# A change to a kernel

A Trainium2 kernel in raw Bass. Each change is traced through the code before it is run; then its result is given, and at the end why.

## The inputs

From the reference program:

~~~python
D_MODEL = 1024
BATCH = 1
SEQ = 256
DEPTH = 2
N_MIXERS = 2
N_SSM_LAYERS = (DEPTH + 1) // 2
N_ATT_LAYERS = DEPTH // 2
SSM_WIDTH = D_MODEL // 2
SSM_CH = 16
SSM_GROUPS = SSM_WIDTH // SSM_CH
SSM_STATE = 64
DT_MIN, DT_MAX = 1e-3, 1e-1
HEAD_DIM = 64
N_HEADS = D_MODEL // HEAD_DIM
N_KV_HEADS = N_HEADS // 4
KV_GROUP = N_HEADS // N_KV_HEADS
IDX_HEADS = max(4, D_MODEL // 128)
IDX_DIM = 64
TOPK_MAX = 256
Q_BLOCK = 128
ROPE_THETA = 10000.0
ATT_SPLITS = (N_HEADS * HEAD_DIM, N_KV_HEADS * HEAD_DIM, N_KV_HEADS * HEAD_DIM,
              IDX_HEADS * IDX_DIM, IDX_DIM, IDX_HEADS)
ATT_IN_COLS = sum(ATT_SPLITS)
D_FF = 4 * D_MODEL
NORM_EPS = 1e-6
DEPTH_2 = 1
SSD_EXPAND = 2
D_INNER = SSD_EXPAND * D_MODEL
SSD_HEAD_DIM = 64
SSD_HEADS = D_INNER // SSD_HEAD_DIM
SSD_GROUPS = 8
D_STATE = 128
SSD_CONV = 4
SSD_CHUNK = 128
SSD_CONV_DIM = D_INNER + 2 * SSD_GROUPS * D_STATE
SSD_NORM_GROUP = D_INNER // SSD_GROUPS
ATTN_WINDOWS = (128, 512, 2048)
ATTN_BLOCK = 128
def setup_inputs(seed=0):
    out = dict(first_inputs(seed))
    for name, value in second_inputs(seed + 1).items():
        if name != "x":
            out[name + "_2"] = value
    return out
def setup_inputs(seed=0):
    import zlib
    import numpy as np
    out = dict(_drawn_inputs(seed))
    spreads = {}
    factors = {'ssm_lam_re': 49.958,
     'norm1_g_2': 2.832,
     'ssd_conv_b_2': 8.0,
     'd_skip_2': 21.654,
     'ssd_norm_g_2': 4.318,
     'q_norm_g_2': 8.0,
     'k_norm_g_2': 8.0,
     'norm2_g_2': 3.214,
     'ffn_conv_b_2': 8.0}
    for name, (base, spread) in spreads.items():
        noise = np.random.default_rng([zlib.crc32(name.encode()), seed]).standard_normal(out[name].shape)
        drawn = base * np.exp(spread * noise) if base else spread * noise
        out[name] = __import__('jax').numpy.asarray(drawn.astype(out[name].dtype))
    for name, factor in factors.items():
        out[name] = (out[name] * factor).astype(out[name].dtype)
    return out
~~~

## The kernel

This version passes the check below. Parts that the changes do not touch are left out, as marked.

~~~python
import concourse.bass as bass
from concourse import mybir
from contextlib import ExitStack
import numpy as np
F32 = mybir.dt.float32
F32R = mybir.dt.float32r
BF16 = mybir.dt.bfloat16
I32 = mybir.dt.int32
ALU = mybir.AluOpType
ACT = mybir.ActivationFunctionType
AXIS = mybir.AxisListType
P = 128
SEQ = 256
TB = SEQ // P
D = 1024
KD = D // P
EPS = 1e-6
# ... lines 18 to 24 left out
NH, NKV, HD, IH, TOPK = 16, 4, 64, 8, 64
# ... lines 26 to 36 left out
AW = 3 * 8 * 64
# ... lines 38 to 42 left out
C_ID, C_UU, C_GT, C_NEGT, C_CAUS, C_DIL, C_COS, C_SIN, C_SEL, C_PAR = (
# ... lines 44 to 46 left out
R_CB, R_FB, R_SN, R_QG, R_KG = 0, 32, 76, 92, 93
# ... lines 48 to 50 left out
JOBS2 = [(2 * pr + hh, tb) for pr in range(4) for tb in range(TB) for hh in range(2)]
G_WX, G_WB, G_WC, G_BX, G_BB, G_BC, G_NG, G_D, G_DT, G_A, G_NB, G_END = 0, 8, 12, 16, 18, 19, 20, 22, 24, 32, 40, 52
N_S5, N_LATE = 9, 12
P_ATT, P_B2, P_SSD, P_WOUT2 = 37, 82, 111, 143
# ... lines 55 to 71 left out
    def link(self, ins):
        ins.then_inc(self.sem, 1)
        self.n += 1
        self.eng.wait_ge(self.sem, self.off + self.n)
# ... lines 76 to 81 left out
def build(nc, ins, out):
    ctx = ExitStack()
    with ctx:
# ... lines 85 to 87 left out
        def S(name):
            if name not in sems:
                sems[name] = ctx.enter_context(nc.semaphore(name))
            return sems[name]
        raw = sb("raw", [P, 2, 2, 1024])
        HI = sb("HI", [P, 4, 2048], F32R)
        LO = sb("LO", [P, 4, 2048], F32R)
        XH = sb("XH", [P, KD, SEQ], F32R)
        XL = sb("XL", [P, KD, SEQ], F32R)
        HH = sb("HH", [P, 2, 2, SEQ], F32R)
        HL = sb("HL", [P, 2, 2, SEQ], F32R)
        OH = HH[:, :, :, :].rearrange("p a b t -> p (a b) t")
        OL = HL[:, :, :, :].rearrange("p a b t -> p (a b) t")
# ... lines 101 to 108 left out
        gpost = sb("gpost", [P, D])
        gpre = sb("gpre", [P, D])
        half = sb("half", [P, 24])
# ... lines 112 to 120 left out
        acc = ctx.enter_context(nc.psum_tensor("acc", [P, TB, D], F32))
        wk = ctx.enter_context(nc.psum_tensor("wk", [P, 4, 512], F32))
        accf = acc[:, :, :].rearrange("p a n -> p (a n)")
        def carve(at, *shape):
            n = int(np.prod(shape))
            v = arena[:, at:at + n]
            if len(shape) == 2:
                return v.rearrange("p (a b) -> p a b", a=shape[0])
            if len(shape) == 3:
                return v.rearrange("p (a b c) -> p a b c", a=shape[0], b=shape[1])
            return v
        ident = cst[:, C_ID:C_ID + P]
# ... lines 133 to 135 left out
        def pcol(block, r):
            return cols[:, block, r:r + 1]
# ... lines 138 to 175 left out
        left = carve(10128, TB, SEQ)
        keep = carve(10640, TB, SEQ)
        p1 = carve(11152, 3, 512)
        pT1 = carve(12688, 2, 512)
        qk2 = carve(0, TB, AW)
# ... lines 181 to 197 stand in the diff
        xconv = carve(2568, 2, SEQ)
        xtanh = carve(3080, 2, SEQ)
        xsc = carve(3592, 2, 2, SEQ)
        bcpad = carve(4616, 2, 260)
        bconv = carve(5136, 2, SEQ)
# ... lines 203 to 218 left out
        yf = y[:, :, :].rearrange("p b n -> p (b n)")
# ... lines 220 to 232 left out
        def _(sp):
            ring = Ring()
            def load(a, b, shape):
# ... lines 236 to 238 left out
                for part, src in zip("ab", (a, b)):
                    if not first:
                        sp.wait_ge(S(f"lo_{part}"), piece - 1)
                    dst = raw[:, s % 2, "ab".index(part), 0:rows_k * n]
                    sp.dma_start(dst.rearrange("p (k n) -> p k n", n=n), src).then_inc(S(f"loaded_{part}{s % 2}"), 16)
# ... lines 244 to 321 left out
        SMALL = {P_ATT + 8: 8 * ATT_TAIL, P_B2: 8 * SH}
# ... lines 323 to 327 left out
        def low_part(eng, tensor_tensor, ring, part, n):
            s, _, piece = ring.next()
            m = n // 2
            cs = slice(0, m) if part == "a" else slice(m, n)
            eng.wait_ge(S(f"hi_{part}"), piece + 1)
            tensor_tensor(LO[:, s, cs], raw[:, s % 2, "ab".index(part), 0:m], HI[:, s, cs].bitcast(F32),
                          ALU.subtract).then_inc(S(f"lo_{part}"), 1)
        def turn_table(eng, link, i0, i1, at):
            e = e_tab[:, i0:i1]
            eng.tensor_copy(e[:, :, 0, 1:2], sm5[:, 5, i0:i1].unsqueeze(2))
            link(eng.tensor_copy(e[:, :, 1, 1:2], sm5[:, 4, i0:i1].unsqueeze(2)))
            L = 1
            while L < SEQ:
                n = min(L, SEQ - 1 - L)
                er, ei = e[:, :, 0, 1:1 + n], e[:, :, 1, 1:1 + n]
                ur = e[:, :, 0, L:L + 1].to_broadcast([P, i1 - i0, n])
                ui = e[:, :, 1, L:L + 1].to_broadcast([P, i1 - i0, n])
# ... lines 345 to 349 left out
                link(eng.tensor_tensor(nr, nr, tmp, ALU.subtract))
# ... lines 351 to 354 left out
        def _(pool):
            ring = Ring()
            steps = Steps(pool, S("pool_step"))
            G = nc.gpsimd
            nc.gpsimd.memset(ones[:, :], 1.0).then_inc(S("ones_set"), 1)
            steps.link(G.memset(half[:, :], -0.5))
            def row_rstd(e):
                for tb in range(TB):
                    cs = slice(tb, tb + 1)
# ... lines 364 to 373 stand in the diff
            def loop(turns, per, first):
                with pool.Fori(0, turns) as i:
                    ring.enter(i, per)
                    for j in range(4 * per):
# ... lines 378 to 380 left out
            upto(1)
            pool.wait_ge(S("sin5_ready"), 1)
            turn_table(G, steps.link, E_SPLIT, ST, 1536)
            upto(3)
            for i in range(ST):
                b = i % 2
                pool.wait_ge(S("bu_read"), i + 1)
                G.tensor_tensor(rotB[:, b, 0, :], rotB[:, b, 1, :], rotB[:, b, 0, :], ALU.subtract)\
# ... lines 389 to 392 left out
                G.tensor_tensor(prod_im[:, b, 0, :], zz[:, b, 0, :], e_tab[:, i, 1, :], ALU.mult)
                G.tensor_tensor(prod_im[:, b, 1, :], zz[:, b, 1, :], e_tab[:, i, 0, :], ALU.mult)\
                    .then_inc(S("xi5_ready"), 1)
            upto(6)
            row_rstd(1)
            row_rstd(2)
            upto(8)
            upto(5)
            loop(7, 1, 9)
            upto(P_ATT + 1)
            row_rstd(3)
            row_rstd(4)
            upto(P_ATT + 14)
            row_rstd(5)
            row_rstd(6)
            upto(P_ATT + 16)
            loop(7, 1, P_ATT + 17)
# ... lines 410 to 419 stand in the diff
                steps.enter(i, 0)
                for j in range(8):
                    low_part(pool, G.tensor_tensor, ring, "b", 2048)
            ring.leave(3)
            upto(P_WOUT2 + 5)
            row_rstd(9)
            upto(P_WOUT2 + 8)
            loop(9, 1, P_WOUT2 + 9)
            upto(P_WOUT2 + 4 + 43)
        @block.tensor
        def _(pe):
            ring = Ring()
            mm = nc.tensor.matmul
            def arrived():
                s, _, piece = ring.next()
                pe.wait_ge(S("lo_a"), piece + 1)
                pe.wait_ge(S("lo_b"), piece + 1)
                return s
            def used(ins):
                ins.then_inc(S("piece_done"), 1)
            def three(o, lh, ll, rh, rl, start, stop, skip=False):
                mm(o, lh, rh, start=start, stop=False, skip_group_check=skip)
                mm(o, lh, rl, start=False, stop=False, skip_group_check=skip)
                return mm(o, ll, rh, start=False, stop=stop, skip_group_check=skip)
            def ch_major(s, bank, paired=False):
                for j in range(2):
                    for k in range(KD):
                        w = (j * KD + k) * P if paired else k * 256 + j * P
                        last = three(wk[:, bank, j * SEQ:(j + 1) * SEQ], HI[:, s, w:w + P], LO[:, s, w:w + P],
                                     XH[:, k, :], XL[:, k, :], k == 0, k == KD - 1)
                return last
            def tok_major(s, outs, k0, kt, n, start, stop, xh=XH, xl=XL, skip=False):
                for tb in range(TB):
                    for k in range(kt):
                        ts = slice(tb * P, (tb + 1) * P)
                        last = three(outs(tb), xh[:, k0 + k, ts], xl[:, k0 + k, ts], HI[:, s, k * n:(k + 1) * n],
                                     LO[:, s, k * n:(k + 1) * n], start and k == 0, stop and k == kt - 1, skip)
                return last
            def clear_acc():
                for q in range(4):
                    mm(accf[:, q * 512:(q + 1) * 512], zero_bf[:, 0:P], zero_bf[:, :], start=True, stop=False,
                       skip_group_check=True)
            def down(s, tiles, last_group, kt=2):
                for tb in range(TB):
                    ts = slice(tb * P, (tb + 1) * P)
                    for kk in range(kt):
                        xh, xl = tiles(kk)
                        stop = last_group and kk == kt - 1
                        for lhs, w, end in ((xh, HI, False), (xh, LO, False), (xl, HI, stop)):
# ... lines 469 to 611 left out
            for job, (tb, h0, nh) in enumerate(IJOBS):
                if job >= 4:
                    pe.wait_ge(S("rel_read"), job - 3)
                K = P * (tb + 1)
                for b in range(nh):
                    hd = h0 + 2 * b
# ... lines 618 to 621 left out
            def scores1(n):
                tb, h0, nh = JOBS1[n]
                K = P * (tb + 1)
# ... lines 625 to 628 left out
                for b in range(nh):
                    hd = h0 + 2 * b
                    hs = slice(64 * (hd % 2), 64 * (hd % 2) + 64)
                    last = mm(wk[:, n % 4, b * K:(b + 1) * K], qT1[hs, hd // 2, tb * P:(tb + 1) * P],
                              kT1[hs, hd // 4, 0:K], start=True, stop=True)
                last.then_inc(S("s1_psum"), 1)
            def weighted1(n):
# ... lines 636 to 639 left out
                for b in range(4):
                    last = nc.tensor.transpose(accf[:, (n % 2) * 512 + b * P:(n % 2) * 512 + (b + 1) * P],
                                               p1[:, n % 3, b * P:(b + 1) * P], ident)
# ... lines 643 to 646 left out
                for b in range(nh):
                    hd = h0 + 2 * b
                    o = 1024 + (n % 2) * 512 + b * P
                    for kb in range(tb + 1):
                        last = mm(accf[64 * (hd % 2):64 * (hd % 2) + 64, o:o + P],
                                  pj[:, kb, VOFF + (hd // 4) * 64:VOFF + (hd // 4) * 64 + 64],
                                  pT1[:, n % 2, (b * (tb + 1) + kb) * P:(b * (tb + 1) + kb + 1) * P],
                                  start=(kb == 0), stop=(kb == tb))
# ... lines 655 to 663 left out
            for p in range(4):
                s = arrived()
                used(down(s, lambda kk: (XH[:, 2 * p + kk, :], XL[:, 2 * p + kk, :]), p == 3))
            mlp(1)
            norm_transpose(4)
# ... lines 669 to 706 stand in the diff
                if n >= 2:
                    pe.wait_ge(S("s2_read"), n - 1)
                hs = slice(64 * (hd % 2), 64 * (hd % 2) + 64)
                for gi in range(3):
                    o = (n % 2) * 1024 + gi * K
# ... lines 712 to 726 stand in the diff
                elif n == 0:
                    pe.wait_ge(S("cs_read"), 1)
                for b in range(nb):
# ... lines 730 to 750 stand in the diff
            for p in range(2):
                s = arrived()
                used(down(s, lambda kk: (OH[:, 2 * p + kk, :], OL[:, 2 * p + kk, :]), p == 1))
            pe.wait_ge(S("merged_attn"), 1)
            clear_acc()
            def ssd_step(g, par, proj, ssd, fin, first=False):
                gpv = gp[:, 1 - par, :]
                def decay_rows(m):
                    b = m % 2
                    if m >= 2:
                        pe.wait_ge(S("L_read"), g * 4 - 4 + m - 1)
                    elif not first:
                        if m == 0:
                            pe.wait_ge(S("bc_read"), g)
                        elif not (isinstance(g, int) and g < 2):
                            pe.wait_ge(S("y_read"), g - 1)
                    a0 = gpv[:, G_A + m:G_A + m + 1].to_broadcast([P, P])
                    a1 = gpv[:, G_A + 4 + m:G_A + 5 + m].to_broadcast([P, P])
                    mm(wk[:, b, 0:P], id_bf[:, :], neg_bf[:, :], start=True, stop=False, skip_group_check=True)
                    mm(wk[:, b, 2 * P:3 * P], id_bf[:, :], neg_bf[:, :], start=False, stop=False, skip_group_check=True)
# ... lines 771 to 785 stand in the diff
                    for j in range(2):
                        last = mm(wk[:, 3, 0:SEQ], ones[:, :], sq2[:, j, :], start=(j == 0), stop=(j == 1))
                    last.then_inc(S("gn_psum"), 1)
                if ssd:
                    pe.wait_ge(S("xsc_ready"), g)
                    if fin:
                        pe.wait_ge(S("gn_read"), g - 1)
                    for j in range(2):
                        for tb in range(TB):
                            o = tb * 256 + j * P
                            last = nc.tensor.transpose(wk[:, 3, o:o + P], xsc[:, 1 - par, j, tb * P:(tb + 1) * P], ident)
                    last.then_inc(S("X_psum"), 1)
                    decay_rows(2)
                    decay_rows(3)
                if proj:
                    pe.wait_ge(S("z_read"), g + 1)
                    s = arrived()
                    used(ch_major(s, 2))
                if fin:
                    pe.wait_ge(S("Y_lo"), g - 1)
                    s = arrived()
                    end = isinstance(g, int) and g == 9
                    used(down(s, lambda kk: (HH[:, par, kk, :], HL[:, par, kk, :]), end))
                if ssd:
# ... lines 810 to 812 left out
                    mm(wk[:, 3, 0:SEQ], bc[:, 0, 0:P], bc[:, 1, :], start=True, stop=True)
                    mm(wk[:, 3, SEQ:SEQ + P], bc[:, 0, P:SEQ], bc[:, 1, P:SEQ], start=True, stop=True)\
                        .then_inc(S("CB_psum"), 1)
                if proj:
                    if ssd:
                        pe.wait_ge(S("L_read"), g * 4 - 1)
                    s = arrived()
                    used(ch_major(s, 0, True))
                if ssd:
                    for m in range(4):
# ... lines 823 to 825 left out
                        ps = slice(64 * (m % 2), 64 * (m % 2) + 64)
                        o = (m // 2) * SEQ
                        mm(wk[ps, 1, o:o + SEQ], Xt[:, 0, m * 64:(m + 1) * 64], Lm[:, m, 0:SEQ],
                           start=True, stop=False, skip_group_check=True)
                        last = mm(wk[ps, 1, o + P:o + SEQ], Xt[:, 1, m * 64:(m + 1) * 64], Lm[:, m, SEQ:SEQ + P],
# ... lines 831 to 881 left out
        def _(act):
# ... lines 883 to 894 left out
            with nc.allow_non_contiguous_dma(reason="two vectors of 32"):
                for dst, src in s5_loads(ins, rows, pair, braw, craw):
                    nc.scalar.dma_start(dst, src).then_inc(S("s5_in"), 16)
                nc.scalar.dma_start(cst[:, P:], ins["consts"][:, P:]).then_inc(S("consts_in"), 16)
                for dst, src in late_loads(ins, rows, alog, dtb):
                    nc.scalar.dma_start(dst, src).then_inc(S("late_in"), 16)
# ... lines 901 to 904 left out
            def hi_next():
# ... lines 906 to 909 left out
                for j, part in enumerate("ab"):
                    act.wait_ge(S(f"loaded_{part}{s % 2}"), k * 32 + (16 * (s // 2) + 16))
                    A(HI[:, s, j * m:(j + 1) * m], raw[:, s % 2, j, 0:m], ACT.Copy).then_inc(S(f"hi_{part}"), 1)
            def hi_to(n):
                while ring.n <= n:
                    hi_next()
            def done(n):
                act.wait_ge(S("piece_done"), n + 1)
            def squares(src, tb, sem, count):
                act.wait_ge(S(sem), count)
                A(y[:, tb, :], src[:, tb, :], ACT.Square, accum_out=ssq[:, tb:tb + 1]).then_inc(S("ssq_ready"), 1)
# ... lines 921 to 926 left out
            def xT_high(n):
                for q in range(4):
                    tb, b = q // 2, q % 2
                    act.wait_ge(S("xT_psum"), 4 * n + q + 1)
                    A(XH[:, 4 * b:4 * b + 4, tb * P:(tb + 1) * P], wk[:, q, :].rearrange("p (k t) -> p k t", k=4),
                      ACT.Copy).then_inc(S("xT_hi"), 1)
# ... lines 933 to 942 left out
            A(pairb[:, :], accf[:, P:P + 32], ACT.Copy).then_inc(S("cols_ready"), 1)
# ... lines 944 to 971 left out
            for q in range(4):
                act.wait_ge(S("yv_ready"), q + 1)
                steps.link(A(zf[:, q, :], yv[:, q, :], ACT.Gelu_apprx_tanh))
                A(XH[:, q, :], zf[:, q, :], ACT.Copy).then_inc(S("z_hi"), 1)
# ... lines 976 to 1020 left out
            for c in range(5):
# ... lines 1022 to 1025 left out
                for tb in range(TB):
                    b = 2 * (c % 2) + tb
                    last = A(pj[:, tb, c * 512:c * 512 + w], wk[:, b, 0:w], ACT.Copy)
                last.then_inc(S("pj_read"), 1)
            hi_to(P_ATT + 12)
            for n in range(10):
                tb, job = n // 5, n % 5
                act.wait_ge(S("qkT_psum"), n + 1)
                dst = [qT1[:, 0:4], qT1[:, 4:8], kT1, qiT, None][job]
                ts = slice(tb * P, (tb + 1) * P)
                if job == 4:
                    last = A(kiT[:, ts], wk[:, n % 4, 0:P], ACT.Copy)
                else:
                    last = A(dst[:, :, ts], wk[:, n % 4, :].rearrange("p (b t) -> p b t", b=4), ACT.Copy)
# ... lines 1040 to 1045 left out
            def exps1(n):
                tb, h0, nh = JOBS1[n]
                K = P * (tb + 1)
                act.wait_ge(S("m1_ready"), n + 1)
                for b in range(nh):
                    s = p1[:, n % 3, b * K:(b + 1) * K]
                    last = A(s, s, ACT.Exp, bias=small[:, n % 2, 1, b:b + 1], scale=HD ** -0.5,
                             accum_out=small[:, n % 2, 2, b:b + 1])
                last.then_inc(S("e1_ready"), 1)
            def copies1(n):
# ... lines 1056 to 1059 left out
                A(pT1[:, n % 2, :], accf[:, (n % 2) * 512:(n % 2 + 1) * 512], ACT.Copy).then_inc(S("pT1_ready"), 1)
                act.wait_ge(S("o1_psum"), n + 1)
                o = 1024 + (n % 2) * 512
                hs = slice(64 * (h0 % 2), 64 * (h0 % 2) + 64)
                A(XH[hs, h0 // 2:h0 // 2 + nh, tb * P:(tb + 1) * P],
                  accf[hs, o:o + nh * P].rearrange("p (a t) -> p a t", t=P), ACT.Copy).then_inc(S("o1_hi"), 1)
            exps1(0)
            for n in range(len(JOBS1)):
                if n + 1 < len(JOBS1):
                    exps1(n + 1)
                copies1(n)
            hi_to(P_ATT + 14)
            post(3, P_ATT + 12)
# ... lines 1073 to 1083 stand in the diff
                      scale=gcol).then_inc(S("qkT2_read"), 1)
            hi_to(P_B2 + 3)
            act.wait_ge(S("sp_arg"), 1)
            A(sp2[:, :, :], sp2[:, :, :], ACT.Exp).then_inc(S("sp_exp"), 1)
            for c in range(9):
# ... lines 1089 to 1102 stand in the diff
                         accf[:, 1024 + n * 32:1024 + (n + 1) * 32].rearrange("p (g m) -> p g m", g=SG),
# ... lines 1104 to 1138 stand in the diff
            def ssd_step(g, par, piece, proj, ssd, fin, splits, first=False):
                gpv = gp[:, 1 - par, :]
                def decays(m):
                    act.wait_ge(S("L_psum"), g * 4 - 4 + m + 1)
                    if not (isinstance(g, int) and g < 2):
                        act.wait_ge(S("y_psum"), g - 1)
                    for blk, c in ((0, 0), (1, 8), (2, 4)):
                        last = A(Lm[:, m, blk * P:(blk + 1) * P], wk[:, m % 2, blk * P:(blk + 1) * P], ACT.Exp,
                                 bias=gpv[:, G_NB + c + m:G_NB + c + m + 1])
# ... lines 1148 to 1157 stand in the diff
                        act.wait_ge(S("yz_ready"), g - 1)
                    A(zc[:, par, :, :], wk[:, 2, :].rearrange("p (j t) -> p j t", j=2), ACT.Copy, scale=0.5)\
# ... lines 1160 to 1165 stand in the diff
                if splits >= 3:
                    hi_next()
                if fin:
                    act.wait_ge(S("yn_ready"), g - 1)
                    A(HH[:, par, :, :], yn[:, :, :], ACT.Copy).then_inc(S("Y_hi"), 1)
                if proj:
# ... lines 1172 to 1174 left out
                    A(xpad[:, :, 3:3 + SEQ], wk[:, 2, :].rearrange("p (j t) -> p j t", j=2), ACT.Copy)\
# ... lines 1176 to 1178 left out
                if proj:
# ... lines 1180 to 1186 left out
                    A(bcpad[:, :, 3:3 + SEQ], wk[:, 0, :].rearrange("p (j t) -> p j t", j=2), ACT.Copy)\
# ... lines 1188 to 1195 left out
                if ssd:
# ... lines 1197 to 1199 left out
                    A(sq2[:, :, :], yz[:, 1 - par, :, :], ACT.Square).then_inc(S("sq_ready"), 1)
# ... lines 1201 to 1209 left out
            hi_to(P_WOUT2 + 2)
            for b in range(4):
                act.wait_ge(S("mT_psum"), b + 1)
                A(XH[:, 2 * b:2 * b + 2, :], wk[:, b, :].rearrange("p (k t) -> p k t", k=2), ACT.Copy)\
# ... lines 1214 to 1229 left out
            def ffn_hi(c, par):
                act.wait_ge(S("fh_ready"), c + 1)
                A(HH[:, par, 0, :], fhid[:, par, :], ACT.Copy).then_inc(S("f_hi"), 1)
# ... lines 1233 to 1252 left out
        def _(dve):
# ... lines 1254 to 1256 left out
            V = nc.vector
            TT, TS, STT = V.tensor_tensor, V.tensor_scalar, V.scalar_tensor_tensor
            def lo_next():
                low_part(dve, TT, ring, "a", size(ring.n))
            def lo_to(n):
                while ring.n <= n:
                    lo_next()
            def done(n):
                dve.wait_ge(S("piece_done"), n + 1)
            def rsqrt(v, t, r):
                link(TS(r.bitcast(I32), v.bitcast(I32), -0.5, 1597463007.0, ALU.mult, ALU.add))
                for _ in range(3):
                    link(STT(t, r, -0.5, r, ALU.mult, ALU.mult))
                    link(TT(t, t, v, ALU.mult))
                    link(STT(r, t, 1.5, r, ALU.add, ALU.mult))
# ... lines 1272 to 1277 left out
            def xT_low(n):
                for q in range(4):
                    tb, b = q // 2, q % 2
                    dve.wait_ge(S("xT_hi"), 4 * n + q + 1)
                    ks, ts = slice(4 * b, 4 * b + 4), slice(tb * P, (tb + 1) * P)
                    TT(XL[:, ks, ts], wk[:, q, :].rearrange("p (k t) -> p k t", k=4), XH[:, ks, ts].bitcast(F32),
                       ALU.subtract).then_inc(S("xT_lo"), 1)
# ... lines 1285 to 1319 left out
            TS(v5[6], v5[6], -1.0, float(np.pi / 2), ALU.mult, ALU.add).then_inc(S("ang5_ready"), 1)
# ... lines 1321 to 1381 left out
            def z_low(q):
                dve.wait_ge(S("z_hi"), q + 1)
                TT(XL[:, q, :], zf[:, q, :], XH[:, q, :].bitcast(F32), ALU.subtract).then_inc(S("z_lo"), 1)
# ... lines 1385 to 1425 left out
            def mlp(layer, first):
# ... lines 1427 to 1429 left out
                def hidden(c, par):
# ... lines 1431 to 1433 left out
                    TT(HL[:, par, :, :], sq_b[:, par, :].rearrange("p (j t) -> p j t", j=2),
                       HH[:, par, :, :].bitcast(F32), ALU.subtract).then_inc(S("hid_lo"), 1)
# ... lines 1436 to 1479 left out
            for tb in range(TB):
                K = P * (tb + 1)
                sc, lf, kp = score[:, tb, 0:K], left[:, tb, 0:K], keep[:, tb, 0:K]
                for job, (jtb, h0, nh) in enumerate(IJOBS):
# ... lines 1484 to 1486 left out
                    for b in range(nh):
                        hd = h0 + 2 * b
# ... lines 1489 to 1503 left out
            def masked1(n):
                tb, h0, nh = JOBS1[n]
                K = P * (tb + 1)
# ... lines 1507 to 1510 left out
                TT(s, wk[:, n % 4, :].rearrange("p (a k) -> p a k", a=nh),
                   keep[:, tb, 0:K].unsqueeze(1).to_broadcast([P, nh, K]), ALU.add).then_inc(S("s1_read"), 1)
# ... lines 1513 to 1516 left out
            def normed1(n):
                tb, h0, nh = JOBS1[n]
                K = P * (tb + 1)
# ... lines 1520 to 1524 left out
            def o1_low(n):
# ... lines 1526 to 1528 left out
                ts = slice(tb * P, (tb + 1) * P)
                hs = slice(64 * (h0 % 2), 64 * (h0 % 2) + 64)
                TT(XL[hs, h0 // 2:h0 // 2 + nh, ts], accf[hs, o:o + nh * P].rearrange("p (a t) -> p a t", t=P),
                   XH[hs, h0 // 2:h0 // 2 + nh, ts].bitcast(F32), ALU.subtract).then_inc(S("o1_lo"), 1)
# ... lines 1533 to 1541 left out
            lo_to(P_ATT + 14)
# ... lines 1543 to 1546 left out
            lo_to(P_B2 + 3)
            done(P_B2)
# ... lines 1549 to 1553 left out
            TS(sp1[:, :, :], sp1[:, :, :], 0.0, None, ALU.max).then_inc(S("sp_arg"), 1)
            dve.wait_ge(S("sp_exp"), 1)
            link(TS(sp3[:, :, :], sp2[:, :, :], 2.0, None, ALU.add))
            link(V.reciprocal(sp3[:, :, :], sp3[:, :, :]))
            link(TT(sp2[:, :, :], sp2[:, :, :], sp3[:, :, :], ALU.mult))
            link(TT(sp3[:, :, :], sp2[:, :, :], sp2[:, :, :], ALU.mult))
            link(TS(dt_tok[:, :, :], sp3[:, :, :], 2.0 / 17, 2.0 / 15, ALU.mult, ALU.add))
            for n in (13, 11, 9, 7, 5, 3, 1):
                link(TT(dt_tok[:, :, :], dt_tok[:, :, :], sp3[:, :, :], ALU.mult))
                link(TS(dt_tok[:, :, :], dt_tok[:, :, :], 2.0 / n, None, ALU.add))
# ... lines 1564 to 1567 left out
                last = STT(a_tok[:, tb, :], dt_tok[:, tb, :], -1.0, alog[:, :], ALU.mult, ALU.mult)
            last.then_inc(S("a_ready"), 1)
            dve.wait_ge(S("a_ready"), 1)
            for tb in range(TB):
                for at, t in ((G_DT, dt_tok), (G_A, a_tok)):
# ... lines 1573 to 1601 stand in the diff
                dve.wait_ge(S("s2_read"), n + 1)
                link(V.tensor_reduce(small[:, n % 2, 0, 0:1], s, AXIS.X, ALU.max))
                TS(small[:, n % 2, 1, 0:1], small[:, n % 2, 0, 0:1], -HD ** -0.5, None, ALU.mult)\
                    .then_inc(S("m2_ready"), 1)
            def normed2(n):
# ... lines 1607 to 1613 stand in the diff
                ts = slice(tb * P, (tb + 1) * P)
# ... lines 1615 to 1630 stand in the diff
            link(TS(g_ssd[:, :, :], g_ssd[:, :, :], 0.5, 0.5, ALU.mult, ALU.add))
            done(P_SSD - 1)
            for tb in range(TB):
                last = TT(y[:, tb, :], y[:, tb, :], acc[:, tb, :], ALU.mult)
            V.memset(xpad[:, :, 0:3], 0.0)
            V.memset(bcpad[:, :, 0:3], 0.0).then_inc(S("merged_attn"), 1)
            dve.wait_ge(S("merged_attn"), 1)
            lo_to(P_SSD + 2)
            def conv4(dst, src, w, b):
                link(TS(dst, src[:, 0:SEQ], w[0], b, ALU.mult, ALU.add))
                for k in (1, 2):
                    link(STT(dst, src[:, k:k + SEQ], w[k], dst, ALU.mult, ALU.add))
                return STT(dst, src[:, 3:3 + SEQ], w[3], dst, ALU.mult, ALU.add)
            def ssd_step(g, par, proj, ssd, fin, splits, first=False):
# ... lines 1645 to 1649 left out
                if fin:
                    dve.wait_ge(S("gn_psum"), g - 1)
                    TS(gv_[:, :], wk[:, 3, 0:SEQ], 1.0 / 256, EPS, ALU.mult, ALU.add).then_inc(S("gn_read"), 1)
                    dve.wait_ge(S("gn_read"), g - 1)
                    rsqrt(gv_[:, :], gt_[:, :], gr_[:, :])
# ... lines 1655 to 1658 left out
                if proj:
                    gi = g if isinstance(g, int) else g
                    V.tensor_copy(gpn, gpall[:, bass.ds(gi, 1), :].rearrange("p a n -> p (a n)"))\
                        .then_inc(S("gp_ready"), 1)
                    dve.wait_ge(S("gp_ready"), g + 1)
                if ssd:
# ... lines 1665 to 1667 left out
                    for tb in range(TB):
                        last = TT(Xt[:, tb, :].rearrange("p (m d) -> p m d", m=4),
                                  wk[:, 3, tb * SEQ:(tb + 1) * SEQ].rearrange("p (m d) -> p m d", m=4),
                                  gpv[:, G_DT + 4 * tb:G_DT + 4 * tb + 4].unsqueeze(2).to_broadcast([P, 4, HD]), ALU.mult)
                    last.then_inc(S("X_read"), 1)
                if fin:
                    dve.wait_ge(S("Y_hi"), g - 1)
                    TT(HL[:, par, :, :], yn[:, :, :], HH[:, par, :, :].bitcast(F32), ALU.subtract)\
# ... lines 1676 to 1688 left out
                if ssd:
                    dve.wait_ge(S("CB_psum"), g)
                    V.tensor_copy(cbs[:, :], wk[:, 3, 0:384]).then_inc(S("CB_read"), 1)
# ... lines 1692 to 1741 left out
            for b in range(4):
                dve.wait_ge(S("mT_hi"), b + 1)
                TT(XL[:, 2 * b:2 * b + 2, :], wk[:, b, :].rearrange("p (k t) -> p k t", k=2),
                   XH[:, 2 * b:2 * b + 2, :].bitcast(F32), ALU.subtract).then_inc(S("mT_lo"), 1)
# ... lines 1746 to 1820 left out
        for part in range(2):
            loads.append((rows[at:at + 1, 2, 64 * part:64 * part + 64], ins[name]))
    return loads
def constants():
# ... lines 1825 to 1835 left out
    half = HD // 2
# ... lines 1837 to 1839 left out
    for b in range(TB):
        ts = slice(b * P, (b + 1) * P)
# ... lines 1842 to 1868 left out
~~~

## The check

Each version is built for the chip and then run in the instruction-level simulator with its race detector on. The run must end, and the outputs must be finite and agree with the reference within bounds. A version can fail by a data race, a semaphore race, a deadlock, NaN or inf, wrong values, a read of memory that it has not written, or a refusal by the build. The simulator fills memory that was never written with NaN and refuses most reads of bytes that still belong to an earlier tile.

## Change 1, to the kernel above

~~~diff
--- before.py
+++ after.py
@@ -181,17 +181,18 @@
         v2 = carve(3072, TB, AW)
         qT2 = carve(6144, 12, SEQ)
         kT2 = carve(9216, 12, SEQ)
-        p2 = carve(0, 2, 768)
-        pT2 = carve(1536, 2, 768)
+        p2 = carve(0, 3, 768)
+        pT2 = [carve(2304, 768), gpost[:, 0:768]]
+        sqh = y[:, :, :].rearrange("p b n -> p (b n)").rearrange("p (u m) -> p u m", u=2)
         g_ssd = carve(12288, TB, D)
         dt_tok = carve(14336, TB, SH)
         a_tok = carve(14400, TB, SH)
         sp1 = carve(14464, TB, SH)
         sp2 = carve(14528, TB, SH)
         sp3 = carve(14592, TB, SH)
-        hv2 = carve(14656, 24)
-        ht2 = carve(14680, 24)
-        hr2 = carve(14704, 24)
+        hv2 = carve(14656, 16)
+        ht2 = carve(14680, 16)
+        hr2 = carve(14704, 16)
         zc = carve(0, 2, 2, SEQ)
         zt = carve(1024, 2, 2, SEQ)
         xpad = carve(2048, 2, 260)
@@ -364,10 +365,6 @@
                     pool.wait_ge(S("ssq_ready"), TB * e + tb + 1)
                     steps.link(G.tensor_scalar(nv[:, cs], ssq[:, cs], 1.0 / D, EPS, ALU.mult, ALU.add))
                     G.tensor_tensor(rstd[:, cs], nv[:, cs], half[:, cs], ALU.pow).then_inc(S("rstd_ready"), 1)
-            def head_rstd(which):
-                for tb in range(TB):
-                    pool.wait_ge(S("hv_ready"), TB * which + tb + 1)
-                    G.tensor_tensor(hr2[:, :], hv2[:, :], half[:, :], ALU.pow).then_inc(S("hr_ready"), 1)
             def upto(n):
                 while ring.n <= n:
                     low_part(pool, nc.gpsimd.tensor_tensor, ring, "b", size(ring.n))
@@ -410,10 +407,6 @@
             upto(P_B2 + 1)
             row_rstd(7)
             row_rstd(8)
-            upto(P_B2 + 9)
-            head_rstd(0)
-            upto(P_B2 + 22)
-            head_rstd(1)
             upto(P_SSD + 5)
             with pool.Fori(0, 3) as i:
                 ring.enter(i, 2)
@@ -669,38 +662,53 @@
             xT_wait(4)
             s = arrived()
             used(tok_major(s, lambda tb: wk[:, tb, 0:SH], 0, KD, SH, True, True))
-            def qk_transpose(which):
+            def qk_transpose(c):
+                j = c % 6 if c < 3 else c - 3
+                pe.wait_ge(S("qk2_normed"), j + 1)
                 for tb in range(TB):
-                    for t in range(3):
-                        n = which * 6 + tb * 3 + t
-                        if n == 0 or n == 6:
-                            pe.wait_ge(S("qk2_ready"), which + 1)
-                        if n >= 2:
-                            pe.wait_ge(S("qkT2_read"), n - 1)
-                        for b in range(4):
-                            c = (t * 4 + b) * P
-                            last = nc.tensor.transpose(accf[:, (n % 2) * 512 + b * P:(n % 2) * 512 + (b + 1) * P],
-                                                       qk2[:, tb, c:c + P], ident)
-                        last.then_inc(S("qkT2_psum"), 1)
+                    n = TB * j + tb
+                    if n >= 2:
+                        pe.wait_ge(S("qkT2_read"), n - 1)
+                    for b in range(4):
+                        col = (c % 3) * 512 + b * P
+                        last = nc.tensor.transpose(accf[:, (n % 2) * 512 + b * P:(n % 2) * 512 + (b + 1) * P],
+                                                   qk2[:, tb, col:col + P], ident)
+                    last.then_inc(S("qkT2_psum"), 1)
             for c in range(9):
                 if c == 0:
                     pe.wait_ge(S("dt_read"), 1)
+                elif 5 <= c < 8:
+                    pe.wait_ge(S("v2_read"), c - 4)
                 elif c >= 2:
-                    pe.wait_ge(S("qkv2_read"), c - 1)
-                for half in range(2):
+                    pe.wait_ge(S("qk2_normed"), c - 1 if c < 5 else c - 4)
+                for part in range(2):
                     s = arrived()
-                    last = tok_major(s, lambda tb: wk[:, 2 * (c % 2) + tb, :], 4 * half, 4, 512, half == 0, half == 1)
+                    last = tok_major(s, lambda tb: wk[:, 2 * (c % 2) + tb, :], 4 * part, 4, 512, part == 0, part == 1)
                     used(last)
-                if c == 5:
-                    qk_transpose(0)
+                if c >= 1 and not 3 <= c - 1 < 6:
+                    qk_transpose(c - 1)
             pe.wait_ge(S("a_ready"), 1)
             UU, GT = cst[:, C_UU:C_UU + P], cst[:, C_GT:C_GT + P]
             for n, (lhs, b) in enumerate(((UU, 0), (UU, 1), (GT, 0))):
                 last = mm(accf[:, 1024 + n * 32:1024 + (n + 1) * 32], lhs, a_tok[:, b, :], start=True, stop=True)
             last.then_inc(S("cs_psum"), 1)
-            qk_transpose(1)
+            gate_slot = [0]
+            def gate_half(c, tb):
+                if tb == 0:
+                    if c >= 1:
+                        pe.wait_ge(S("gate_read"), c)
+                    gate_slot[0] = arrived()
+                s = gate_slot[0]
+                for k in range(KD):
+                    ts = slice(tb * P, (tb + 1) * P)
+                    last = three(accf[:, 1536 + tb * 256:1536 + (tb + 1) * 256], XH[:, k, ts], XL[:, k, ts],
+                                 HI[:, s, k * 256:(k + 1) * 256], LO[:, s, k * 256:(k + 1) * 256], k == 0, k == KD - 1)
+                if tb == 1:
+                    used(last)
+            gate_half(0, 0)
+            gate_half(0, 1)
+            qk_transpose(8)
             pe.wait_ge(S("qkT2_read"), 12)
-            pe.wait_ge(S("qkv2_read"), 9)
             def scores2(n):
                 hd, tb = JOBS2[n]
                 K = P * (tb + 1)
@@ -712,15 +720,17 @@
                     last = mm(wkf[:, o:o + K], qT2[hs, gi * 4 + hd // 2, tb * P:(tb + 1) * P],
                               kT2[hs, gi * 4 + hd // 2, 0:K], start=True, stop=True)
                 last.then_inc(S("s2_psum"), 1)
+            def transposed2(n):
+                hd, tb = JOBS2[n]
+                pe.wait_ge(S("p2_ready"), n + 1)
+                if n >= 1:
+                    pe.wait_ge(S("pT2_ready"), n)
+                for b in range(3 * (tb + 1)):
+                    last = nc.tensor.transpose(accf[:, b * P:(b + 1) * P], p2[:, n % 3, b * P:(b + 1) * P], ident)
+                last.then_inc(S("pT2_psum"), 1)
             def weighted2(n):
                 hd, tb = JOBS2[n]
                 nb = 3 * (tb + 1)
-                pe.wait_ge(S("p2_ready"), n + 1)
-                if n >= 1:
-                    pe.wait_ge(S("pT2_ready"), n)
-                for b in range(nb):
-                    last = nc.tensor.transpose(accf[:, b * P:(b + 1) * P], p2[:, n % 2, b * P:(b + 1) * P], ident)
-                last.then_inc(S("pT2_psum"), 1)
                 pe.wait_ge(S("pT2_ready"), n + 1)
                 if n >= 2 and n % 2 == 0:
                     pe.wait_ge(S("o2_lo"), n // 2)
@@ -730,21 +740,21 @@
                     gi, kb = b // (tb + 1), b % (tb + 1)
                     c = gi * 512 + hd * 64
                     last = mm(accf[64 * (hd % 2):64 * (hd % 2) + 64, 1024:1024 + P], v2[:, kb, c:c + 64],
-                              pT2[:, n % 2, b * P:(b + 1) * P], start=(b == 0), stop=(b == nb - 1))
+                              pT2[n % 2][:, b * P:(b + 1) * P], start=(b == 0), stop=(b == nb - 1))
                 if n % 2:
                     last.then_inc(S("o2_psum"), 1)
-            def gate_piece(c):
-                if c >= 1:
-                    pe.wait_ge(S("gate_read"), c)
-                s = arrived()
-                used(tok_major(s, lambda tb: accf[:, 1536 + tb * 256:1536 + (tb + 1) * 256], 0, KD, 256, True, True))
+            N2 = len(JOBS2)
             scores2(0)
-            for n in range(16):
-                if n + 1 < 16:
-                    scores2(n + 1)
-                if n % 2 == 0:
-                    gate_piece(n // 2)
-                weighted2(n)
+            scores2(1)
+            for n in range(N2 + 1):
+                if n + 2 < N2:
+                    scores2(n + 2)
+                if n < N2:
+                    transposed2(n)
+                if n >= 1:
+                    weighted2(n - 1)
+                if n < 14:
+                    gate_half(1 + n // 2, n % 2)
             pe.wait_ge(S("o2_lo"), 8)
             pe.wait_ge(S("gate_read"), 8)
             clear_acc()
@@ -771,15 +781,15 @@
                     mm(wk[:, b, 0:P], a0, cst[:, C_UU:C_UU + P], start=False, stop=False, skip_group_check=True)
                     mm(wk[:, b, P:3 * P], a1, cst[:, C_UU:C_UU + 2 * P], start=False, stop=True,
                        skip_group_check=True).then_inc(S("L_psum"), 1)
-                if ssd:
-                    pe.wait_ge(S("gp_ready"), g)
-                    decay_rows(0)
-                    decay_rows(1)
                 if proj:
                     if not first:
                         pe.wait_ge(S("xs_read"), g)
                     s = arrived()
                     used(ch_major(s, 2))
+                if ssd:
+                    pe.wait_ge(S("gp_ready"), g)
+                    decay_rows(0)
+                    decay_rows(1)
                 if fin:
                     pe.wait_ge(S("sq_ready"), g - 1)
                     pe.wait_ge(S("CB_read"), g - 1)
@@ -1073,11 +1083,11 @@
             mlp(1, P_ATT + 13)
             pre(3)
             xT_high(4)
-            def qk_evac(which):
-                gcol = pcol(2, R_QG if which == 0 else R_KG)
-                dst = qT2 if which == 0 else kT2
-                for n in range(6 * which, 6 * which + 6):
-                    tb, t = (n % 6) // 3, n % 3
+            def qk_evac(c):
+                gcol = pcol(2, R_QG if c < 3 else R_KG)
+                dst, t = (qT2 if c < 3 else kT2), c % 3
+                for tb in range(TB):
+                    n = TB * (c if c < 3 else c - 3) + tb
                     act.wait_ge(S("qkT2_psum"), n + 1)
                     A(dst[:, 4 * t:4 * t + 4, tb * P:(tb + 1) * P],
                       accf[:, (n % 2) * 512:(n % 2 + 1) * 512].rearrange("p (b t) -> p b t", b=4), ACT.Copy,
@@ -1089,14 +1099,18 @@
                 n = P_B2 + 1 + 2 * c + 1
                 hi_to(n + 3)
                 done(n)
-                dst = v2 if 3 <= c < 6 else qk2
-                if c == 6:
-                    act.wait_ge(S("qkT2_psum"), 6)
-                for tb in range(TB):
-                    last = A(dst[:, tb, (c % 3) * 512:(c % 3 + 1) * 512], wk[:, 2 * (c % 2) + tb, :], ACT.Copy)
-                last.then_inc(S("qkv2_read"), 1)
-                if c == 5:
-                    qk_evac(0)
+                if 3 <= c < 6:
+                    for tb in range(TB):
+                        last = A(v2[:, tb, (c - 3) * 512:(c - 2) * 512], wk[:, 2 * (c % 2) + tb, :], ACT.Copy)
+                    last.then_inc(S("v2_read"), 1)
+                else:
+                    j = c if c < 3 else c - 3
+                    if j >= 2:
+                        act.wait_ge(S("qk2_normed"), j - 1)
+                    A(sqh[:, j % 2, :], wk[:, 2 * (c % 2):2 * (c % 2) + 2, :].rearrange("p b n -> p (b n)"), ACT.Square)\
+                        .then_inc(S("qk2_sq"), 1)
+                if c >= 1 and not 3 <= c - 1 < 6:
+                    qk_evac(c - 1)
             act.wait_ge(S("cs_psum"), 1)
             for n in range(3):
                 last = A(gpall[:, :, G_NB + 4 * n:G_NB + 4 * n + 4],
@@ -1104,35 +1118,43 @@
                          ACT.Copy, scale=(-1.0 if n < 2 else 1.0))
             last.then_inc(S("cs_read"), 1)
             hi_to(P_B2 + 22)
-            qk_evac(1)
             def exps2(n):
                 hd, tb = JOBS2[n]
                 act.wait_ge(S("m2_ready"), n + 1)
-                s = p2[:, n % 2, 0:3 * P * (tb + 1)]
+                s = p2[:, n % 3, 0:3 * P * (tb + 1)]
                 A(s, s, ACT.Exp, bias=small[:, n % 2, 1, 0:1], scale=HD ** -0.5,
                   accum_out=small[:, n % 2, 2, 0:1]).then_inc(S("e2_ready"), 1)
             def copies2(n):
                 hd, tb = JOBS2[n]
                 w = 3 * P * (tb + 1)
                 act.wait_ge(S("pT2_psum"), n + 1)
-                A(pT2[:, n % 2, 0:w], accf[:, 0:w], ACT.Copy).then_inc(S("pT2_ready"), 1)
-                if n % 2:
-                    act.wait_ge(S("o2_psum"), n // 2 + 1)
-                    A(OH[:, hd // 2, tb * P:(tb + 1) * P], accf[:, 1024:1024 + P], ACT.Copy).then_inc(S("o2_hi"), 1)
+                A(pT2[n % 2][:, 0:w], accf[:, 0:w], ACT.Copy).then_inc(S("pT2_ready"), 1)
+            def o2_high(j):
+                hd, tb = JOBS2[2 * j + 1]
+                act.wait_ge(S("o2_psum"), j + 1)
+                A(OH[:, hd // 2, tb * P:(tb + 1) * P], accf[:, 1024:1024 + P], ACT.Copy).then_inc(S("o2_hi"), 1)
             def gate_evac(c):
                 done(P_B2 + 19 + c)
                 dst = g_ssd if c < 4 else y
                 A(dst[:, :, (c % 4) * 256:(c % 4 + 1) * 256],
                   accf[:, 1536:2048].rearrange("p (b n) -> p b n", b=TB), ACT.Tanh, scale=0.5)\
                     .then_inc(S("gate_read"), 1)
+            gate_evac(0)
+            qk_evac(8)
+            N2 = len(JOBS2)
             exps2(0)
-            for n in range(16):
-                if n + 1 < 16:
-                    exps2(n + 1)
-                if n % 2 == 0:
-                    hi_to(P_B2 + 19 + n // 2 + 3)
-                    gate_evac(n // 2)
-                copies2(n)
+            exps2(1)
+            for n in range(N2 + 1):
+                if n < N2:
+                    copies2(n)
+                if n + 2 < N2:
+                    exps2(n + 2)
+                if n >= 1 and n % 2 == 0:
+                    o2_high(n // 2 - 1)
+                if n < 14 and n % 2 == 0:
+                    hi_to(P_B2 + 19 + n // 2 + 4)
+                elif n < 14:
+                    gate_evac(1 + n // 2)
             hi_to(P_SSD + 1)
             act.wait_ge(S("merged_attn"), 1)
             hi_to(P_SSD + 2)
@@ -1148,10 +1170,6 @@
                     last.then_inc(S("L_read"), 1)
                 if splits != 3:
                     hi_next()
-                if ssd:
-                    act.wait_ge(S("gp_ready"), g)
-                    decays(0)
-                    decays(1)
                 if proj:
                     done(piece)
                     if not (isinstance(g, int) and g < 2):
@@ -1160,6 +1178,10 @@
                         .then_inc(S("z_read"), 1)
                     act.wait_ge(S("z_read"), g + 1)
                     A(zt[:, par, :, :], zc[:, par, :, :], ACT.Tanh).then_inc(S("zt_ready"), 1)
+                if ssd:
+                    act.wait_ge(S("gp_ready"), g)
+                    decays(0)
+                    decays(1)
                 if ssd:
                     decays(2)
                     decays(3)
@@ -1573,29 +1595,29 @@
                     last = V.tensor_copy(gpall[:, :, at + 4 * tb:at + 4 * tb + 4],
                                          t[:, tb, :].rearrange("p (g m) -> p g m", g=SG))
             link(last)
-            def head_norm(which):
-                dve.wait_ge(S("qkv2_read"), 3 if which == 0 else 9)
+            def head_norm(c):
+                j, t = (c if c < 3 else c - 3), c % 3
+                dve.wait_ge(S("qk2_sq"), j + 1)
+                link(V.tensor_reduce(hv2[:, :], sqh[:, j % 2, :].rearrange("p (a d) -> p a d", d=HD), AXIS.X, ALU.add))
+                link(TS(hv2[:, :], hv2[:, :], 1.0 / HD, EPS, ALU.mult, ALU.add))
+                rsqrt(hv2[:, :], ht2[:, :], hr2[:, :])
                 for tb in range(TB):
-                    x = qk2[:, tb, :].rearrange("p (a d) -> p a d", d=HD)
-                    link(TT(yf[:, 0:AW], qk2[:, tb, :], qk2[:, tb, :], ALU.mult))
-                    link(V.tensor_reduce(hv2[:, :], yf[:, 0:AW].rearrange("p (a d) -> p a d", d=HD), AXIS.X, ALU.add))
-                    TS(hv2[:, :], hv2[:, :], 1.0 / HD, EPS, ALU.mult, ALU.add).then_inc(S("hv_ready"), 1)
-                    dve.wait_ge(S("hr_ready"), TB * which + tb + 1)
-                    last = TT(x, x, hr2[:, :].unsqueeze(2).to_broadcast([P, 24, HD]), ALU.mult)
-                    if tb == 0:
-                        link(last)
-                last.then_inc(S("qk2_ready"), 1)
-            lo_to(P_B2 + 9)
-            head_norm(0)
+                    last = TT(qk2[:, tb, t * 512:(t + 1) * 512].rearrange("p (a d) -> p a d", d=HD),
+                              wk[:, 2 * (c % 2) + tb, :].rearrange("p (a d) -> p a d", d=HD),
+                              hr2[:, 8 * tb:8 * tb + 8].unsqueeze(2).to_broadcast([P, 8, HD]), ALU.mult)
+                last.then_inc(S("qk2_normed"), 1)
+            for c in range(9):
+                lo_to(P_B2 + 1 + 2 * c + 1 + 3)
+                if not 3 <= c < 6:
+                    head_norm(c)
             lo_to(P_B2 + 22)
-            head_norm(1)
             def masked2(n):
                 hd, tb = JOBS2[n]
                 K = P * (tb + 1)
                 dve.wait_ge(S("s2_psum"), n + 1)
-                if n >= 2:
-                    dve.wait_ge(S("pT2_psum"), n - 1)
-                s = p2[:, n % 2, 0:3 * K]
+                if n >= 3:
+                    dve.wait_ge(S("pT2_psum"), n - 2)
+                s = p2[:, n % 3, 0:3 * K]
                 o = (n % 2) * 1024
                 TT(s.rearrange("p (g k) -> p g k", g=3), wkf[:, o:o + 3 * K].rearrange("p (g k) -> p g k", g=3),
                    dilm[:, :, SEQ - K:SEQ], ALU.add).then_inc(S("s2_read"), 1)
@@ -1607,7 +1629,7 @@
                 hd, tb = JOBS2[n]
                 dve.wait_ge(S("e2_ready"), n + 1)
                 link(V.reciprocal(small[:, n % 2, 3, 0:1], small[:, n % 2, 2, 0:1]))
-                s = p2[:, n % 2, 0:3 * P * (tb + 1)]
+                s = p2[:, n % 3, 0:3 * P * (tb + 1)]
                 TS(s, s, small[:, n % 2, 3, 0:1], None, ALU.mult).then_inc(S("p2_ready"), 1)
             def o2_low(j):
                 hd, tb = JOBS2[2 * j + 1]
@@ -1615,16 +1637,19 @@
                 dve.wait_ge(S("o2_hi"), j + 1)
                 TT(OL[:, hd // 2, ts], accf[:, 1024:1024 + P], OH[:, hd // 2, ts].bitcast(F32), ALU.subtract)\
                     .then_inc(S("o2_lo"), 1)
+            N2 = len(JOBS2)
             masked2(0)
-            for n in range(16):
-                if n + 1 < 16:
-                    masked2(n + 1)
-                if n % 2 == 0:
-                    lo_to(P_B2 + 19 + n // 2 + 3)
-                normed2(n)
-                if n % 2 == 0 and n >= 2:
+            masked2(1)
+            normed2(0)
+            for n in range(N2 + 1):
+                if n + 1 < N2:
+                    normed2(n + 1)
+                if n + 2 < N2:
+                    masked2(n + 2)
+                if n >= 1 and n % 2 == 0:
                     o2_low(n // 2 - 1)
-            o2_low(7)
+                if n < 14 and n % 2 == 0:
+                    lo_to(P_B2 + 19 + n // 2 + 4)
             lo_to(P_SSD + 1)
             dve.wait_ge(S("gate_read"), 8)
             TS(yf, yf, 0.5, 0.5, ALU.mult, ALU.add)
~~~

### Trace

1. The hunks in order.
 - Carves: `p2` gets three slots (0..2304). `pT2` becomes arena 2304..3072 plus `gpost[:, 0:768]`. `sqh` views `y` as two halves of 1024. `hv2`, `ht2`, `hr2` shrink to 16.
 - Pool: `head_rstd` and its two calls go, with `hv_ready` and `hr_ready`.
 - PE: `qk_transpose` runs per column block c, the waits in the c loop change, `gate_half` is added and the attention loop is skewed. In `ssd_step` the z projection moves ahead of the decay rows.
 - ACT: per-block `qk_evac`, Square into `sqh`, `v2_read`, `o2_high`, a skewed loop, and z evacuation before `decays(0)`.
 - DVE: `head_norm` per block from PSUM, and a skewed loop.

2. Carves. `carve` with one dim returns `arena[:, at:at+n]`, so `pT2[0]` ends at 3072, where `v2` begins. `p2` and `pT2[0]` lie on `qk2` (0..3072). Can `masked2(0)` overwrite `qk2` too early? It waits for `s2_psum`, and PE issues `scores2(0)` after `pe.wait_ge(S("qkT2_read"), 12)`, which follows every transpose. Closed. `y` is defined on lines left out; the passing code uses it in `yf`.

3. Waits of the projection loop. Block c uses wk banks 2(c%2) and the next.
 - c=2 waits `qk2_normed` 1 (block 0), c=3 waits 2, c=4 waits 3.
 - c=5, 6, 7 wait `v2_read` 1, 2, 3 (blocks 3, 4, 5).
 - c=8 waits `qk2_normed` 4, which is block 6 (j=3).
 Each is the last reader of the same banks. ACT's Square and DVE's multiply read the same banks; DVE waits `qk2_sq` j+1, so they never meet.

4. `sqh` reuse. ACT at j>=2 waits `qk2_normed` j-1, so the reduce of j-2 is finished. `hv2` takes 1024/64 = 16 sums, and `hr2[:, 8*tb:8*tb+8]` matches the token block, since `p (b n)` puts tb outermost. `rsqrt` links each step, including the last, so DVE reads no stale `hr2`. The multiply has one PSUM tensor and one SBUF tensor, which is legal on VectorE.

5. `qk2` reuse. Block 6 rewrites the columns of block 0. DVE waits `qk2_sq` 4; ACT reached that Square after `qk_evac(2)`, which had waited `qkT2_psum` 6. Closed.

6. Transposes. j runs 0,1,2 then 3,4,5, with n=2j+tb from 0 to 11. PE's n>=2 waits `qkT2_read` n-1, the evacuation of n-2 in the same bank. At the end, `qk_transpose(8)` (n=10,11) needs reads 9 and 10 from `qk_evac(7)`, which ACT runs at c=8. ACT then takes `cs_psum`, `hi_to(P_B2 + 22)`, `gate_evac(0)`, `qk_evac(8)`. PE issues cs, gate 0, transposes 8 in the same order. No cycle.

7. Pieces. Block 8 ends at P_B2+18 and gate c is P_B2+19+c. ACT at c=8 has high parts through P_B2+21, and DVE runs `lo_to` to P_B2+21 before `head_norm(8)`. So `gate_half(0, 0)` has its piece. Pool's plain `upto(P_SSD + 5)` now covers the removed calls. `hi_to(P_B2 + 23)` at n=0 needs a slot freed by piece 19, finished before `gate_evac(0)`. At n=12, piece 29 needs piece 25 (gate 6, PE trips 10 and 11). Closed.

8. Attention, first trips. PE issues scores 0, 1, 2, then transposed 0; scores 2 waits `s2_read` 1. DVE issues masked 0, masked 1, normed 0, normed 1, masked 2. ACT issues exps 0, exps 1, copies 0, exps 2. `normed2(0)` needs only `exps2(0)`, and `transposed2(0)` needs `p2_ready` 1. All advance.

9. Middle trip, n=3. `weighted2(2)` waits `o2_lo` 1, from `o2_low(0)` in DVE trip 2, behind `normed2(3)` and `masked2(4)`. `masked2(4)` needs scores 4 (PE trip 2) and `pT2_psum` 2. `o2_low(0)` needs `o2_high(0)` in ACT trip 2, which needs `weighted2(1)` in PE trip 2. Every source is earlier than PE trip 3.

10. Last trips. `weighted2(15)` is in PE trip 16, `o2_high(7)` and `o2_low(7)` in trip 16. `weighted2(14)` in trip 15 waits `o2_lo` 7, from `o2_low(6)` in DVE trip 14. Gate evacuations at odd n 1..13 give c=1..7, and `gate_read` ends at 8. Closed.

11. Buffers in that loop. `p2[n%3]` is rewritten after `pT2_psum` n-2, the transpose of n-3. `small[n%2]` is rewritten by `masked2(n+2)` after `normed2(n)`. ACT writes `pT2[n%2]` after `pT2_psum` n+1; PE issued `weighted2(n-2)` before that transpose, and the Trainium skill's TensorE page says MATMULs complete in program order. Output bank 2 is guarded by `o2_lo`, and first by `cs_read`. Gate groups share acc bank 3: clearing bits for tb=1 leaves the finished tb=0 data.

12. `gpost` as `pT2[1]`. Who else writes it? Its gains are used by `post(3, ...)`, done before block 0. Its loads stand in the omitted loader lines. If a reload came right after `post(3)`, the ACT copies would destroy the gains or race with the DMA. If it comes with late pieces, the ring's `lo_` waits order it behind attention. The printed lines show neither, and the deciding lines are left out.

13. `y` under gates 4..7. The last `sqh` read precedes `qk2_normed` 6, then `qkT2_psum` 12, which `qk_evac(8)` waited. Closed.

14. `ssd_step`. PE writes bank 2 after `xs_read` g; decay rows use banks 0 and 1 and keep their waits. ACT's z copy waits `done(piece)`, now earlier on PE, and `yz_ready` g-1, which counts group g-2 and so the last reader of the same parity of `zc` and `zt`. `gp_ready` g comes from step g-1. PE's `decay_rows(2)` needs `decays(0)`, which on ACT follows only the z copy and tanh. No new cycle in the printed lines.

15. Weighing. Semaphore counts, slots, banks and piece numbers all close in the printed lines. The riskiest new access is ACT's write into `gpost[:, 0:768]`. Its earlier reader is closed by block 0 following `post(3)`; whether it is reloaded later is not visible, so a race or wrong gains there is the residual risk. The `p2`/`pT2` rotation is closed by `pe.wait_ge(S("pT2_ready"), n + 1)` and PE order. The forecast is a pass, with that reservation.

Verdict before the run: it passes the check (chance of passing: 70 in 100).

### Result

The version passed the check.

## Why change 1 passed

A near version failed with a data race:

~~~text
PsumBankConflict: PSUM bank conflict (core 0): PE WRITE(acc) and the earlier Activation READ(acc) both use PSUM bank 2, partitions 0-31, and nothing orders them: the earlier instruction is Activation instruction #500 and engine PE is only synchronized with Activation instructions through #498.
Prior Instruction I-7032 : ACT Activation wait:S[o2_psum]>=1 out=[dt.float32r@HH_set:[[1024, 128], [1, 128]]] in=[dt.float32@acc_set+1024:[[2048, 128], [1, 128]], 0, 1, 0] func=ActivationFunctionType.Copy  update:S[o2_hi]++1
[cut]
~~~

From that version to this one:

~~~diff
--- before.py
+++ after.py
@@ -733,13 +733,12 @@
                 nb = 3 * (tb + 1)
                 pe.wait_ge(S("pT2_ready"), n + 1)
-                if n >= 4 and n % 2 == 0:
-                    pe.wait_ge(S("o2_lo"), n // 2 - 1)
+                if n >= 2 and n % 2 == 0:
+                    pe.wait_ge(S("o2_lo"), n // 2)
                 elif n == 0:
                     pe.wait_ge(S("cs_read"), 1)
-                o = 1024 + (n // 2 % 2) * P
                 for b in range(nb):
                     gi, kb = b // (tb + 1), b % (tb + 1)
                     c = gi * 512 + hd * 64
-                    last = mm(accf[64 * (hd % 2):64 * (hd % 2) + 64, o:o + P], v2[:, kb, c:c + 64],
+                    last = mm(accf[64 * (hd % 2):64 * (hd % 2) + 64, 1024:1024 + P], v2[:, kb, c:c + 64],
                               pT2[n % 2][:, b * P:(b + 1) * P], start=(b == 0), stop=(b == nb - 1))
                 if n % 2:
@@ -1134,6 +1133,5 @@
                 hd, tb = JOBS2[2 * j + 1]
                 act.wait_ge(S("o2_psum"), j + 1)
-                o = 1024 + (j % 2) * P
-                A(OH[:, hd // 2, tb * P:(tb + 1) * P], accf[:, o:o + P], ACT.Copy).then_inc(S("o2_hi"), 1)
+                A(OH[:, hd // 2, tb * P:(tb + 1) * P], accf[:, 1024:1024 + P], ACT.Copy).then_inc(S("o2_hi"), 1)
             def gate_evac(c):
                 done(P_B2 + 19 + c)
@@ -1638,6 +1636,5 @@
                 ts = slice(tb * P, (tb + 1) * P)
                 dve.wait_ge(S("o2_hi"), j + 1)
-                o = 1024 + (j % 2) * P
-                TT(OL[:, hd // 2, ts], accf[:, o:o + P], OH[:, hd // 2, ts].bitcast(F32), ALU.subtract)\
+                TT(OL[:, hd // 2, ts], accf[:, 1024:1024 + P], OH[:, hd // 2, ts].bitcast(F32), ALU.subtract)\
                     .then_inc(S("o2_lo"), 1)
             N2 = len(JOBS2)
~~~

The riskiest place is acc bank 2, the single output slot. The skewed loop puts `weighted2(2)` on PE while ACT and DVE may still read job pair 0. The passing version holds it with `if n >= 2 and n % 2 == 0: pe.wait_ge(S("o2_lo"), n // 2)`. At n=2 that waits for `o2_low(0)`, which itself waited `o2_hi` 1, so both readers are done. At n=0, `cs_read` guards the bank.

The near version alternated offsets 1024 and 1152 and waited only from n=4. A bank holds 512 fp32 columns, so both offsets lie in bank 2 (1024 to 1535), and n=2 had no `o2_lo` wait. The message names the ACT copy waiting `S[o2_psum]>=1` and reading acc+1024, which is `o2_high(0)`. The PE write is cut off, likely `weighted2(2)`: hd 0, partitions 0-63. The numbers fit: its wait `pT2_ready` 3 covers `copies2(2)` (likely #498). `exps2(4)` comes next, then `o2_high(0)` as #500.

The rule is in the message and on the Trainium skill's PSUM page: different engines must be ordered per bank and quadrant, even on disjoint columns. The other counts in the trace also hold.

The trace in hindsight. The forecast was right. Steps 9 and 11 decided it: `weighted2(2)` waits `o2_lo` 1, and "Output bank 2 is guarded by `o2_lo`, and first by `cs_read`". The near version confirms that guard is needed.
Step 14 is false in "follows only the z copy and tanh": on ACT `decays(0)` also follows `if splits != 3: hi_next()`, the `done(piece)` and `yz_ready` waits, and its own `gp_ready` wait. The no-cycle finding survives.
Step 15 names the wrong wait for the rotation. `pe.wait_ge(S("pT2_ready"), n + 1)` only makes `weighted2(n)` follow the copy it reads. As step 11 has it, reuse of `p2` is closed by DVE's `pT2_psum` n-2 wait, and reuse of `pT2` by ACT's `pT2_psum` n+1 wait with PE order.
Step 12 rested on left-out loader lines; the pass settles that doubt for the simulator, not for a chip. Step 14's reading of `yz_ready` rested on left-out lines too.

To carry over. When software pipelining lets one engine write PSUM output while others still read the previous one, compare banks and quadrants rather than column ranges. Then check that the first reuse, not only later ones, waits for the last reader.
